# A change to a kernel

A Trainium2 kernel in raw Bass. Each change is traced through the code before it is run; then its result is given, and at the end why.

## The inputs

From the reference program:

~~~python
D_MODEL = 1024
BATCH = 1
SEQ = 1024
DEPTH = 1
DEC_BATCH = 8
DEC_SEQ = 1
PAST_LEN = 2048
PAGE_SIZE = 128
N_HEADS = 4
QK_NOPE = 128
QK_ROPE = 64
V_DIM = 128
Q_RANK = 384
KV_RANK = 256
ATTN_WIDTH = N_HEADS * V_DIM
CONV_WIDTH = D_MODEL - ATTN_WIDTH
CONV_GROUPS = 4
CONV_K = 3
D_MIX = ATTN_WIDTH + CONV_WIDTH
D_IN = Q_RANK + KV_RANK + QK_ROPE + 3 * CONV_WIDTH
PEER_HEADS = 8
PEER_KEYS = 128
PEER_EXPERTS = PEER_KEYS * PEER_KEYS
PEER_DK = 256
PEER_TOPK = 16
PEER_CHUNK = 128
Q_BLOCK = 128
ROPE_THETA = 10000.0
EPS = 1e-6
SM_SCALE = (QK_NOPE + QK_ROPE) ** -0.5
kernel_name = "hymba_mla_shortconv_peer_step"
_drawn_inputs = setup_inputs
def setup_inputs(seed: int = 0) -> dict:
    key = jax.random.key(seed)
    ks = jax.random.split(key, 32)
    n_pages = PAST_LEN // PAGE_SIZE
    in_use = DEC_BATCH * n_pages
    n_pool = in_use + max(1, in_use // 4)
    f32 = jnp.float32
    def nrm(k, shape, scale):
        return jax.random.normal(k, shape, f32) * scale
    def gain(k, shape):
        return 1.0 + 0.02 * jax.random.normal(k, shape, f32)
    page_table = jax.random.permutation(ks[5], n_pool)[:in_use].reshape(DEC_BATCH, n_pages).astype(jnp.int32)
    return {
        "x_prompt": nrm(ks[0], (BATCH, SEQ, D_MODEL), 1.0),
        "x_sample": nrm(ks[1], (DEC_BATCH, DEC_SEQ, D_MODEL), 1.0),
        "cache_ckv": nrm(ks[2], (DEPTH, n_pool, PAGE_SIZE, KV_RANK), 1.0),
        "cache_krope": nrm(ks[3], (DEPTH, n_pool, PAGE_SIZE, QK_ROPE), 1.0),
        "state_conv": nrm(ks[4], (DEPTH, DEC_BATCH, CONV_K - 1, CONV_WIDTH), 1.0),
        "page_table": page_table,
        "g_mix_norm": gain(ks[6], (DEPTH, D_MODEL)),
        "w_in": nrm(ks[7], (DEPTH, D_MODEL, D_IN), D_MODEL ** -0.5),
        "g_q": gain(ks[8], (DEPTH, Q_RANK)),
        "w_uq": nrm(ks[9], (DEPTH, Q_RANK, N_HEADS, QK_NOPE + QK_ROPE), Q_RANK ** -0.5),
        "g_kv": gain(ks[10], (DEPTH, KV_RANK)),
        "w_uk": nrm(ks[11], (DEPTH, KV_RANK, N_HEADS, QK_NOPE), KV_RANK ** -0.5),
        "w_uv": nrm(ks[12], (DEPTH, KV_RANK, N_HEADS, V_DIM), KV_RANK ** -0.5),
        "conv_w": nrm(ks[13], (DEPTH, CONV_K, CONV_WIDTH), CONV_K ** -0.5),
        "g_attn_out": gain(ks[14], (DEPTH, ATTN_WIDTH)),
        "g_conv_out": gain(ks[15], (DEPTH, CONV_WIDTH)),
        "w_o": nrm(ks[16], (DEPTH, D_MIX, D_MODEL), D_MIX ** -0.5),
        "g_ffn_norm": gain(ks[17], (DEPTH, D_MODEL)),
        "w_query": nrm(ks[18], (DEPTH, D_MODEL, PEER_HEADS * PEER_DK), D_MODEL ** -0.5),
        "sub_keys": nrm(ks[19], (DEPTH, 2, PEER_KEYS, PEER_DK // 2), (PEER_DK // 2) ** -0.5),
        "expert_u": nrm(ks[20], (DEPTH, PEER_EXPERTS, D_MODEL), D_MODEL ** -0.5),
        "expert_v": nrm(ks[21], (DEPTH, PEER_EXPERTS, D_MODEL), 0.5),
        "g_final": gain(ks[22], (D_MODEL,)),
    }
def setup_inputs(seed=0):
    import zlib
    import numpy as np
    out = dict(_drawn_inputs(seed))
    spreads = {}
    factors = {'g_q': 2.844,
     'g_attn_out': 30.939,
     'g_conv_out': 24.453,
     'g_final': 22.617,
     'g_ffn_norm': 16.142}
    for name, (base, spread) in spreads.items():
        noise = np.random.default_rng([zlib.crc32(name.encode()), seed]).standard_normal(out[name].shape)
        drawn = base * np.exp(spread * noise) if base else spread * noise
        out[name] = __import__('jax').numpy.asarray(drawn.astype(out[name].dtype))
    for name, factor in factors.items():
        out[name] = (out[name] * factor).astype(out[name].dtype)
    return out
~~~

## The kernel

This version passes the check below. Parts that the changes do not touch are left out, as marked.

~~~python
from collections import namedtuple
from contextlib import ExitStack
import concourse.bass as bass
from concourse import mybir
F32 = mybir.dt.float32
U32 = mybir.dt.uint32
I32 = mybir.dt.int32
ALU = mybir.AluOpType
ACT = mybir.ActivationFunctionType
AX = mybir.AxisListType
P = 128
D = 1024
DC = D // P
SEQ = 1024
TILES = SEQ // P
SB = 8
# ... lines 17 to 19 left out
H = 4
NOPE = 128
ROPE = 64
QR = 384
KV = 256
CW = 512
D_IN = QR + KV + ROPE + 3 * CW
PH = 8
KEYS = 128
TOPK = 16
SLOTS = PH * TOPK
EPS = 1e-6
SCALE = float(NOPE + ROPE) ** -0.5
# ... lines 33 to 43 left out
G = 4
GROUPS = SLOTS // G
RING = 2 * G
# ... lines 47 to 85 stand in the diff
        def sb(name, shape, dt=F32):
            return ctx.enter_context(nc.sbuf_tensor(name, shape, dt))
        on = namedtuple("Events", EVENTS)(*[ctx.enter_context(nc.semaphore(n)) for n in EVENTS])
# ... lines 89 to 93 left out
        F = [ctx.enter_context(nc.psum_tensor(f"front{i}", [P, 512], F32)) for i in range(6)]
        ident = sb("ident", [P, P])
        ones = sb("ones", [P, P])
        rot = sb("rot", [ROPE, ROPE])
        low_keys = sb("low_keys", [P, 512])
# ... lines 99 to 109 left out
        ckv_rows = sb("ckv_rows", [P, TILES, KV])
        ckvT = sb("ckvT", [P, 2, SEQ])
        krT = sb("krT", [ROPE, SEQ])
# ... lines 113 to 116 left out
        pick_cur = sb("pick_cur", [P, SLOTS], U32)
        pick_next = sb("pick_next", [P, SLOTS], U32)
        gate_cur = sb("gate_cur", [P, SLOTS])
        gate_next = sb("gate_next", [P, SLOTS])
        dots = sb("dots", [P, SLOTS])
        gelu = sb("gelu", [P, SLOTS])
        wgt = sb("wgt", [P, SLOTS])
# ... lines 124 to 132 left out
        q_ro = sb("q_ro", [ROPE, H, P])
# ... lines 134 to 147 left out
        picked_ab = sb("picked_ab", [P, 2, PH, TOPK])
        W = [work[:, k * D:(k + 1) * D] for k in range(5)]
        y_t = W[3]
        zb = W[0][:, 512:1024].rearrange("p (c t) -> p c t", c=4)
# ... lines 152 to 158 stand in the diff
        mix_raw, o_lat = mo[:, 0, :], mo[:, 1, :]
        cand = mo[:, :, :].rearrange("p a b -> p (a b)")
        prompt_keys = [ckv_rows[:, :, :], ckvT[:, :, :].rearrange("p c (n r) -> p (c n) r", r=KV)]
# ... lines 162 to 176 left out
        q_lat = all_rows[:, D:2 * D].rearrange("p (c h t) -> p c h t", c=2, h=H)
        q_lat_s = all_rows[:, 3 * 512:3 * 512 + 2 * H * SB].rearrange("p (c h t) -> p c h t", c=2, h=H)
        def small_col(n, w=1, rows=P):
            return small[0:rows, n:n + w]
        (C_SS, C_MS, C_Y, C_T, C_SS2, C_MS2, C_Y2, C_T2, C_SS3, C_MS3, C_Y3, C_T3, C_MAX, C_NMAX,
         C_L, C_RL) = range(16)
        C_PM, C_GM, C_PL, C_PLS, C_LIM = 16, 20, 24, 28, 32
        C_GS, C_GR = 40, 48
        def after(eng, sem, value):
            if isinstance(value, int) and value <= 0:
                return
            eng.wait_ge(sem, value)
        def waited(eng):
            eng.nop(nofuse=True)
        class Own:
            def __init__(self, eng, sem, base):
                self.eng, self.sem, self.base, self.n = eng, sem, base, 0
            def __call__(self, ins, held=False):
                self.n += 1
                ins.then_inc(self.sem, 1)
# ... lines 197 to 204 stand in the diff
            def load_x(f, T, row=0):
                after(sp, on.x1_kept, f)
                waited(sp)
                src = a["x_prompt"][0, bass.ds(row, P), :] if T == P else a["x_sample"].rearrange("b s d -> (b s) d")
# ... lines 209 to 220 left out
            def load_rope(f, T, row=0):
                after(sp, on.q_roped, f)
                waited(sp)
                sp.dma_start(cos_t[:, 0:T], a["c_rope"][0, :, bass.ds(row, T)]).then_inc(on.rope_loaded, 16)
                sp.dma_start(sin_t[:, 0:T], a["c_rope"][1, :, bass.ds(row, T)]).then_inc(on.rope_loaded, 16)
            def load_w(f, k):
                after(sp, on.w_used, f * PIECES + k - WR + 1)
# ... lines 228 to 234 stand in the diff
                    if k == 2:
                        load_rope(f, T, row)
# ... lines 237 to 247 left out
            sp.dma_start(stage_sub.rearrange("p (c n) -> p c n", c=2),
                         a["sub_keys"][0].rearrange("c k d -> k c d")).then_inc(on.sub_loaded, 16)
            sp.dma_start(low_keys[:], a["c_low"].partition_broadcast(P)).then_inc(on.gains_loaded, 16)
            sp.dma_start(g_ffn[:], a["g_ffn_norm"][0].partition_broadcast(P)).then_inc(on.gains_loaded, 16)
# ... lines 252 to 258 stand in the diff
                                     max_val=a["cache_ckv"].shape[1] - 1)
                for dst, src in what:
                    sp.dma_start(dst, a[src][0, bass.ds(page, 1)].rearrange("a k r -> k (a r)"))\
# ... lines 262 to 277 left out
            for b in range(1, SB):
                if b >= 2:
                    sp.wait_ge(on.page_pv, b - 1)
                for n in range(NPAGES):
# ... lines 282 to 288 stand in the diff
                if t == XN2_PLACE:
                    sp.wait_ge(on.u_free, TILES * SLOTS + RING)
                sp.dma_start(SPREAD[t], a["scratch"][t].partition_broadcast(P)).then_inc(on.srow_loaded, 16)
            sp.wait_ge(on.kv_stored, (TILES + 1) * 2 * 16)
# ... lines 293 to 295 left out
        def _(pe):
# ... lines 297 to 313 left out
            def proj_lat(f, T):
                xT = W[4]
                pe.wait_ge(on.xn_kept, f + 1)
                for k in range(3):
                    w = weights(f, k)
                    for m in range(2 * k, min(2 * k + 2, 5)):
                        dst = F[2][:, m * T:(m + 1) * T] if m < 3 else F[3][:, (m - 3) * T:(m - 2) * T]
# ... lines 321 to 324 left out
            def latent_norm(f, T):
# ... lines 326 to 334 left out
            def kv_rows(f, T):
# ... lines 336 to 357 left out
            def q_proj(f, T):
# ... lines 359 to 370 left out
            def q_latent(f, T):
# ... lines 372 to 382 left out
            def head_start(f, h):
# ... lines 384 to 386 left out
                    pe.wait_ge(on.q_roped, f + 1)
                    pe.wait_ge(on.kv_cols_kept, f + 1)
# ... lines 389 to 416 stand in the diff
                pe.wait_ge(on.zb_kept, f + 1)
# ... lines 418 to 423 left out
            def mix_norm(f, T):
# ... lines 425 to 429 left out
            def mix_out(f, T):
                pe.wait_ge(on.mix_normed, f + 1)
                for j in range(N_OUT):
                    w = weights(f, N_IN + j)
                    dst = F[2 + j // 2][0:T, (j % 2) * 256:(j % 2) * 256 + 256]
# ... lines 435 to 438 left out
            def ffn_turn(f, T):
# ... lines 440 to 545 left out
            def stage(f, T, name, n):
                if name == "turn":
                    turn_in(f, T)
                elif name == "latent":
                    proj_lat(f, T)
                elif name == "latent_norm":
                    latent_norm(f, T)
                elif name == "kv_rows":
                    kv_rows(f, T)
                elif name == "z_in":
                    z_group(f, T, 3, 3)
                elif name == "z_gate":
                    z_group(f, T, 5, 4)
                elif name == "conv":
                    conv_gate(f, T)
                elif name == "q_proj":
                    q_proj(f, T)
                elif name == "q_latent":
                    q_latent(f, T)
                elif name == "head":
                    if n > 0:
                        head_end(f, n - 1)
                    if n < H:
                        head_start(f, n)
                    if n > 0:
                        head_values(f, n - 1)
                elif name == "pages":
                    pages_stage(f, n)
                elif name == "attn":
                    attn_out(f, T)
                elif name == "mix_norm":
                    mix_norm(f, T)
                elif name == "mix_out":
                    mix_out(f, T)
                elif name == "ffn_turn":
                    ffn_turn(f, T)
                elif name == "query":
                    if n > 0:
                        query_end(f, T, n - 1)
# ... lines 585 to 604 stand in the diff
                for h in range(H):
                    for c in range(2):
                        last = nc.tensor.transpose(acc[:, h // 2, (h % 2) * KV + c * P:(h % 2) * KV + (c + 1) * P],
                                                   stage_uk[:, c * 512 + h * P:c * 512 + (h + 1) * P], ident[:])
                last.then_inc(on.uk_turned, 1)
            def turn_keys():
# ... lines 611 to 620 left out
                pe.wait_ge(on.uq_loaded, 16)
                pe.wait_ge(on.uv_loaded, 16)
# ... lines 623 to 629 stand in the diff
                elif name == "kv_rows":
# ... lines 631 to 637 stand in the diff
            pe.wait_ge(on.acc_free, TILES)
            for half in range(2):
                nc.tensor.matmul(acc[0:SB, half, :], ident[0:SB, 0:SB], x1_next[0:SB, half * 512:half * 512 + 512],
# ... lines 641 to 649 left out
        def _(act):
# ... lines 651 to 653 left out
            def stage(own, f, T, name, n):
# ... lines 655 to 665 left out
                elif name == "kv_rows":
                    act.wait_ge(on.kv_turned, f + 1)
# ... lines 668 to 675 stand in the diff
                        nc.scalar.copy(krT[:, bass.ds(f * P, P)], kr_t[:, 1, :]).then_inc(on.kv_cols_kept, 1)
                        ckv_out, kr_out = out["new_ckv_prompt"][0, 0, bass.ds(f * P, P)], out["new_krope_prompt"][0, 0, bass.ds(f * P, P)]
                    else:
                        nc.scalar.copy(page_s[0:1, 0:1], ones[0:1, 0:1]).then_inc(on.kv_rows_kept, 1)
# ... lines 680 to 701 left out
                elif name == "q_latent":
                    act.wait_ge(on.qlat_projected, f + 1)
                    for c in range(2):
                        last = nc.scalar.copy((q_lat if T == P else q_lat_s)[:, c, :, :], F[3 + c][:, 0:4 * T].rearrange("p (h t) -> p h t", h=H))
# ... lines 706 to 716 stand in the diff
                        nc.scalar.copy(o_lat.rearrange("p (c h t) -> p c h t", c=2, h=H)[:, :, n - 1, :],
                                       F[4][:, 0:2 * P].rearrange("p (c t) -> p c t", c=2)).then_inc(on.olat_kept, 1)
                elif name == "pages":
# ... lines 720 to 741 left out
                elif name == "query":
                    if n > 0:
                        act.wait_ge(on.key_scores_made, f * PH + n)
                        after(act, on.top_keys_done, f * PH + n - 1)
                        nc.scalar.copy(keys_s[0:T].rearrange("p c k -> p (c k)"), F[1][0:T, 0:2 * KEYS])\
                            .then_inc(on.key_scores_kept, 1)
# ... lines 748 to 756 stand in the diff
            def diag_group(it, g):
                act.wait_ge(on.w_made, it * GROUPS + g + 1)
                act.wait_ge(on.v_free, RING + it * SLOTS + (g - 1) * G)
                for s in range(g * G, (g + 1) * G):
                    nc.scalar.activation(diag[:, s % RING, :], ident2[:], ACT.Copy, scale=wgt[:, s:s + 1]).then_inc(on.diag_made, 1)
# ... lines 762 to 768 stand in the diff
                nc.scalar.activation(total, total, ACT.Square, accum_out=small_col(C_SS3, 1, T)).then_inc(on.acc_free, 1)
            def scale_start(own, it, T):
                act.wait_ge(on.y_ms, it + 1)
                rsqrt_start(own, small_col(C_Y3, 1, T), small_col(C_MS3, 1, T)).then_inc(on.y_rs, 1)
            def store(it, T):
                act.wait_ge(on.y_made, it + 1)
                dst = out["y_prompt"][0, bass.ds(it * P, P)] if T == P else out["y_sample"].rearrange("b s d -> (b s) d")
                act.dma_start(dst, y_t[0:T, :]).then_inc(on.y_stored, 16)
            def lead(it):
                gelu_group(it, 0)
# ... lines 779 to 815 stand in the diff
        @block.vector
        def _(dve):
# ... lines 818 to 844 left out
            def latents(own, f, T):
# ... lines 846 to 858 left out
                for c in range(5):
                    dst = W[1][:, c * T:(c + 1) * T] if c < 3 else ck_t[:, c - 3, 0:T]
# ... lines 861 to 871 left out
            def conv(own, f, T):
# ... lines 873 to 883 left out
            def q_rope(own, f, T):
# ... lines 885 to 892 left out
                v.tensor_tensor(q_ro[:, :, 0:T], q_ro[:, :, 0:T], t, ALU.add).then_inc(on.q_roped, 1)
            def head_start(own, f, h):
                n = f * H + h
                if h == 0:
# ... lines 897 to 916 stand in the diff
                    dve.wait_ge(on.s_new_made, 1)
# ... lines 918 to 951 left out
            def mix_norm(own, f, T):
# ... lines 953 to 962 left out
            def mix_out(own, f, T):
# ... lines 964 to 970 left out
            def ffn_norm(own, f, T):
# ... lines 972 to 991 left out
            def query(own, f, T, h):
# ... lines 993 to 997 left out
                dve.wait_ge(on.top_keys_done, f * PH + h + 1)
                grid = [T, TOPK, TOPK]
                scores = cand[0:T, h * 256:(h + 1) * 256]
                own(v.tensor_tensor(scores.rearrange("p (a b) -> p a b", a=TOPK), sv[0:T, h, 0, :].unsqueeze(2).to_broadcast(grid),
# ... lines 1002 to 1016 stand in the diff
                own(v.tensor_copy(pos_f[0:T, :, hs], pos_ab[0:T, :, hs]))
                for c in range(2):
                    own(v.tensor_tensor(hit[0:T], pos_f[0:T, c, hs].unsqueeze(3).to_broadcast(grid),
# ... lines 1020 to 1043 stand in the diff
                elif name == "turn":
                    keep_turned(f, T)
                elif name == "latent":
                    square_latents(f, T)
                elif name == "latent_norm":
                    latents(own, f, T)
                elif name == "z_gate":
                    conv_in(own, f, T)
                elif name == "conv":
                    conv(own, f, T)
                elif name == "q_latent":
                    q_rope(own, f, T)
                elif name == "head":
                    if n > 0:
                        head_end(own, f, n - 1)
                    if n < H:
                        head_start(own, f, n)
                elif name == "pages":
                    pages_stage(own, n)
                elif name == "attn":
                    square_mix(f, T)
                elif name == "mix_norm":
                    mix_norm(own, f, T)
                elif name == "mix_out":
                    mix_out(own, f, T)
                elif name == "ffn_norm":
                    ffn_norm(own, f, T)
                elif name == "ffn_turn":
                    keep_ffn_turned(f, T)
                elif name == "query":
# ... lines 1074 to 1107 stand in the diff
                mean(small_col(C_MS3, 1, T), small_col(C_SS3, 1, T), D).then_inc(on.y_ms, 1)
            def finalize(own, it, T):
                dve.wait_ge(on.y_ms, it + 1)
                dve.wait_ge(on.y_rs, it + 1)
                sharpen(own, small_col(C_MS3, 1, T), small_col(C_Y3, 1, T), small_col(C_T3, 1, T))
# ... lines 1113 to 1162 stand in the diff
                    dve.wait_ge(on.vec_kept, 1)
                elif name == "latent":
                    dve.wait_ge(on.uk_turned, 1)
# ... lines 1166 to 1168 left out
                elif name == "z_in":
                    dve.wait_ge(on.sub_turned, 1)
                    own(v.tensor_copy(sub_keysT[:].rearrange("p c k -> p (c k)"), acc[:, 0, 0:2 * KEYS]))
                    dve.wait_ge(on.state_turned, 1)
# ... lines 1173 to 1188 stand in the diff
                v.tensor_tensor_reduce(u_ring[:, t, :], u_ring[:, t, :], SPREAD[t], 1.0, 0.0, ALU.mult, ALU.add,
                                       dots[:, t:t + 1]).then_inc(on.s_dots, 1)
            dve.wait_ge(on.s_gelu, 1)
            v.tensor_tensor(s_fan[:].rearrange("p a b -> p (a b)")[:, 0:SB * SB:SB + 1], gelu[:, 0:SB], wgt[:, 0:SB], ALU.mult)\
                .then_inc(on.s_weights, 1)
            total_square(TILES, SB)
# ... lines 1195 to 1209 stand in the diff
                    else:
                        pool.wait_ge(on.v_free, it * SLOTS + s + 1)
# ... lines 1212 to 1224 stand in the diff
            pool.wait_ge(on.u_free, TILES * SLOTS + RING)
            for t in range(SB):
# ... lines 1227 to 1247 left out
    own = np.full((SB, SB), -BIG, f32)
# ... lines 1249 to 1276 left out
~~~

## The check

Each version is built for the chip and then run in the instruction-level simulator with its race detector on. The run must end, and the outputs must be finite and agree with the reference within bounds. A version can fail by a data race, a semaphore race, a deadlock, NaN or inf, wrong values, a read of memory that it has not written, or a refusal by the build. The simulator fills memory that was never written with NaN and refuses most reads of bytes that still belong to an earlier tile. The race detector takes semaphore waits and drains, with what follows from them, as order. Queue order serves between TensorE's matmuls and transposes, except in the row-tile case below; on another engine it does not order a compute instruction's write after an earlier compute instruction's read, whatever the distance. It also counts as data races, when nothing orders them, two engines on one PSUM bank and 32-partition quadrant, reads included; two matmuls from different row tiles of one tiling mode into one bank and quadrant; and two Pool instructions in which different Q7 cores both read or both write the same 16 partitions, the cores being counted from each operand's start partition. A wait on an engine's compute instruction covers its earlier compute instructions. Most reads of SBUF or PSUM bytes last written under another tensor's name are refused, padding included.

## Change 1, to the kernel above

~~~diff
--- before.py
+++ after.py
@@ -47,39 +47,50 @@
 HB = P // 2
 QUARTERS = 4
 QP = NPAGES // QUARTERS
-_FIRST = ["norm", "turn", "latent", "latent_norm", "kv_rows", "z_in", "z_gate", "conv", "q_proj", "q_latent"]
-_LAST = (["attn", "mix_norm", "mix_out", "ffn_norm", "ffn_turn"] + [("query", h) for h in range(PH // 2 + 1)] + [("select", 0)]
-         + [("query", h) for h in range(PH // 2 + 1, PH + 1)] + [("select", 1)])
-STAGES_PROMPT = _FIRST + [("head", h) for h in range(H + 1)] + _LAST
-STAGES_SAMPLE = _FIRST + [("pages", n) for n in range(SB * QUARTERS + QUARTERS)] + _LAST
-def stages_of(T):
-    return [s if isinstance(s, tuple) else (s, 0) for s in (STAGES_PROMPT if T == P else STAGES_SAMPLE)]
-def beside(g, T):
-    stages = stages_of(T)
-    span = GROUPS - 2 if T == P else GROUPS - 1
-    return [s for i, s in enumerate(stages) if i * span // len(stages) == g]
+PARTS = 4
+HP = PH // PARTS
+PG = GROUPS // PARTS
+_FIRST = ["norm", "turn", "latent", "latent_norm", "z_in", "kv_rows", "z_gate", "conv", "q_proj", "q_latent"]
+_MIX = ["attn", "mix_norm", "mix_out", "ffn_norm", "ffn_turn", ("query", 0)]
+_PARTS = [[("query", h + 1) for h in range(p * HP, (p + 1) * HP)] + [("select", p)] for p in range(PARTS)]
+def _named(stages):
+    return [s if isinstance(s, tuple) else (s, 0) for s in stages]
+FRONT = _named(_FIRST + [("head", h) for h in range(H + 1)] + _MIX + _PARTS[0])
+REST = _named(sum(_PARTS[1:], []))
+SAMPLE = _named(_FIRST + [("pages", n) for n in range(SB * QUARTERS + QUARTERS)] + _MIX) + _named(_PARTS[0]) + REST
+def plan(it):
+    if it < TILES - 1:
+        stages = ([(0, P) + s for s in REST] if it == 0 else []) + [(it + 1, P) + s for s in FRONT + REST]
+        span = GROUPS - 2
+    else:
+        stages = [(it + 1, SB) + s for s in SAMPLE]
+        span = GROUPS - 1
+    return [[s for i, s in enumerate(stages) if i * span // len(stages) == g] for g in range(GROUPS)]
+PLAN = [plan(it) for it in range(TILES)]
 LAST = TILES - 1
 def has_pages(stages):
-    return any(name == "pages" for name, n in stages)
+    return any(name == "pages" for f, T, name, n in stages)
 def block_of(s):
     return s % 2
-DVE_FRONT, DVE_PEER, ACT_FRONT, ACT_PEER = 146, 7, 5, 2
-DVE_MOVE = 4
+def long_heads(f):
+    return max(0, f - 4) * H
+def key_blocks(f, half):
+    return min(4, max(0, f + 1 - 4 * half))
 ROW_GMIX, ROW_GQ, ROW_GKV, ROW_GOUT, ROW_CONV, VEC_ROWS = 0, 8, 11, 13, 21, 33
 EVENTS = """
 value_rows_kept values_turned vec_kept uk_kept state_kept vec_loaded consts_ready uk_loaded sub_loaded
-uq_loaded uv_loaded gains_loaded pages_table_loaded vec_turned uk_turned sub_turned zeroed state_loaded
+uq_loaded uv_loaded gains_loaded pages_table_loaded vec_turned uk_turned sub_turned state_loaded
 state_turned x_loaded rope_loaded w_used in_ms in_rs x_scaled x_turned xn_kept lat_kept lat_squared lat_summed
 lat_ms lat_rs cq_normed kv_normed kr_rotated kr_roped kv_turned kv_rows_kept kv_cols_kept kv_stored zin_kept
 z_kept zb_kept conv_done q_projected q_kept qr_rotated q_roped qlat_projected qlat_kept scores_made
 scores_masked max_made exp_made probs_made probs_turned_a probs_turned_b probs_kept_a probs_kept_b pv_made
 olat_kept attn_projected attn_kept mix_squared mix_summed mix_ms mix_rs mix_normed x1_kept ffn_ms ffn_rs
 xn2_made xn2_turned xn2_kept pq_kept key_scores_made key_scores_kept top_keys_done gate_max_made gate_exp_made
-picked picked_moved picks_moved u_free v_free gelu_done w_made diag_made residual_in y_ms y_rs y_made y_stored
+picked picks_moved u_free v_free gelu_done w_made diag_made residual_in y_ms y_rs y_made y_stored
 acc_free score_rows_made score_rows_kept z_tail_turned z_tail_kept conv_stored s_new_made
 s_new_kept page_turned page_kept page_scores_made page_scores_kept page_max_made page_gmax page_gmax_spread
-page_shifted page_exp page_pv srow_stored srow_loaded s_turned s_slots s_dots s_gelu s_weights dve_front
-dve_peer act_front act_peer dve_setup dve_tail
+page_shifted page_exp page_pv srow_stored srow_loaded s_turned s_slots s_dots s_gelu s_weights dve_own
+act_own
 """.split()
 def build(nc, a, out):
     with ExitStack() as ctx:
@@ -152,7 +163,7 @@
         keys_s = W[2][:, 0:2 * KEYS].rearrange("p (c k) -> p c k", c=2)
         pos_f = W[3][:, 4 * SLOTS:6 * SLOTS].rearrange("p (c h k) -> p c h k", c=2, h=PH)
         pos_ab = W[3][:, 6 * SLOTS:8 * SLOTS].bitcast(U32).rearrange("p (c h k) -> p c h k", c=2, h=PH)
-        hit = W[0].rearrange("p (h k a) -> p h k a", h=PH // 2, k=TOPK)
+        hit = W[0][:, 0:HP * TOPK * TOPK].rearrange("p (h k a) -> p h k a", h=HP, k=TOPK)
         top_s = W[3][:, 2 * SLOTS:3 * SLOTS].rearrange("p (h k) -> p h k", h=PH)
         pos_u = W[3][:, 3 * SLOTS:4 * SLOTS].bitcast(U32).rearrange("p (h k) -> p h k", h=PH)
         x1_next, xn2_next = rows_next[:, 0, :], rows_next[:, 1, :]
@@ -197,8 +208,6 @@
                 self.eng.wait_ge(self.sem, self.base + self.n)
                 if held:
                     waited(self.eng)
-            def check(self, count):
-                assert self.n == count, (self.sem, self.n, count)
         block = ctx.enter_context(nc.Block())
         @block.sync
         def _(sp):
@@ -228,7 +237,7 @@
                 n = DC * PIECE_COLS[k]
                 sp.dma_start(w_ring[:, k % WR, 0:n], a["w_pieces"][k, :, 0:n]).then_inc(w_loaded[k % WR], 16)
             def load_tile(f, T):
-                row = sp.snap(f * P)
+                row = f * P
                 load_x(f, T, row)
                 for k in range(PIECES):
                     load_w(f, k)
@@ -252,7 +261,7 @@
             sp.dma_start(g_fin[:], a["g_final"].partition_broadcast(P)).then_inc(on.gains_loaded, 16)
             for k in range(WR, PIECES):
                 load_w(0, k)
-            with sp.Fori(1, TILES) as f:
+            for f in range(1, TILES):
                 load_tile(f, P)
             def load_page(b, n, what):
                 page = sp.value_load(page_table_sb[0:1, b * NPAGES + n:b * NPAGES + n + 1], min_val=0,
@@ -282,7 +291,7 @@
                     load_page(b, n, [(page_rows(b, n), "cache_ckv"), (pages_kr[b % 2][:, n, :], "cache_krope")])
             for k in range(N_IN + WR, PIECES):
                 load_w(TILES, k)
-            sp.wait_ge(on.picked, TILES + 1)
+            sp.wait_ge(on.picked, PARTS * (TILES + 1))
             sp.dma_start(a["scratch"], xn2_next[0:SB, :]).then_inc(on.srow_stored, 16)
             sp.wait_ge(on.srow_stored, 16)
             for t in sorted(range(SB), key=lambda t: t == XN2_PLACE):
@@ -389,28 +398,33 @@
                 else:
                     pe.wait_ge(on.scores_masked, n)
                 for half in range(2):
-                    ks = slice(half * 512, half * 512 + 512)
+                    ks = slice(half * 512, half * 512 + key_blocks(f, half) * P)
+                    if ks.stop == ks.start:
+                        continue
+                    dst = F[half][:, 0:ks.stop - ks.start]
                     for c in range(2):
-                        nc.tensor.matmul(F[half][:, :], q_lat[:, c, h, :], ckvT[:, c, ks], start=(c == 0), stop=False)
-                    last = nc.tensor.matmul(F[half][:, :], q_ro[:, h, :], krT[:, ks], start=False, stop=True)
+                        nc.tensor.matmul(dst, q_lat[:, c, h, :], ckvT[:, c, ks], start=(c == 0), stop=False)
+                    last = nc.tensor.matmul(dst, q_ro[:, h, :], krT[:, ks], start=False, stop=True)
                 last.then_inc(on.scores_made, 1)
             def head_end(f, h):
                 n = f * H + h
                 pe.wait_ge(on.probs_made, n + 1)
-                for j in range(4):
-                    last = nc.tensor.transpose(F[2][:, j * P:(j + 1) * P], W[0][:, j * P:(j + 1) * P], ident[:])
-                last.then_inc(on.probs_turned_a, 1)
-                for j in range(4):
-                    last = nc.tensor.transpose(F[3][:, j * P:(j + 1) * P], W[0][:, (4 + j) * P:(5 + j) * P], ident[:])
-                last.then_inc(on.probs_turned_b, 1)
+                for half in range(2):
+                    for j in range(key_blocks(f, half)):
+                        last = nc.tensor.transpose(F[2 + half][:, j * P:(j + 1) * P], W[0][:, (4 * half + j) * P:(4 * half + j + 1) * P], ident[:])
+                    if key_blocks(f, half):
+                        last.then_inc(on.probs_turned_b if half else on.probs_turned_a, 1)
             def head_values(f, h):
                 n = f * H + h
                 pe.wait_ge(on.probs_kept_a, n + 1)
-                pe.wait_ge(on.probs_kept_b, n + 1)
+                if key_blocks(f, 1):
+                    pe.wait_ge(on.probs_kept_b, long_heads(f) + h + 1)
+                if h:
+                    pe.wait_ge(on.olat_kept, n)
                 for c in range(2):
-                    for j in range(TILES):
+                    for j in range(f + 1):
                         last = nc.tensor.matmul(F[4][:, c * P:(c + 1) * P], ckv_rows[:, j, c * P:(c + 1) * P],
-                                                W[1][:, j * P:(j + 1) * P], start=(j == 0), stop=(j == TILES - 1))
+                                                W[1][:, j * P:(j + 1) * P], start=(j == 0), stop=(j == f))
                 last.then_inc(on.pv_made, 1)
             def attn_out(f, T):
                 pe.wait_ge(on.olat_kept, (f + 1) * H if T == P else TILES * H + SB)
@@ -585,20 +599,19 @@
                     if n < PH:
                         query_start(f, T, n)
             def turn_picks():
-                pe.wait_ge(on.picked, TILES + 1)
+                pe.wait_ge(on.picked, PARTS * (TILES + 1))
                 nc.tensor.transpose(F[0][:, 0:SB], picked_ab[0:SB, 0, :, :].rearrange("p h k -> p (h k)"), ident[0:SB, 0:SB])
                 nc.tensor.transpose(F[0][:, SB:2 * SB], gate_next[0:SB, :], ident[0:SB, 0:SB]).then_inc(on.s_turned, 1)
             def tile(it, T):
-                for g in range(GROUPS):
-                    stages = beside(g, T)
+                for g, stages in enumerate(PLAN[it]):
                     before = 1 if has_pages(stages) else len(stages)
-                    for name, n in stages[:before]:
-                        stage(it + 1, T, name, n)
+                    for s in stages[:before]:
+                        stage(*s)
                     if T != P and g == GROUPS - 1:
                         turn_picks()
                     v_group(it, g)
-                    for name, n in stages[before:]:
-                        stage(it + 1, T, name, n)
+                    for s in stages[before:]:
+                        stage(*s)
             def turn_weights():
                 pe.wait_ge(on.uk_loaded, 16)
                 pe.wait_ge(on.vec_kept, 1)
@@ -623,7 +636,7 @@
             pe.wait_ge(on.consts_ready, 7 * 16)
             pe.wait_ge(on.vec_loaded, 6 * 16)
             nc.tensor.transpose(acc[:, 0, 0:VEC_ROWS], stage_vec, ident[0:VEC_ROWS, 0:VEC_ROWS]).then_inc(on.vec_turned, 1)
-            for name, n in stages_of(P):
+            for name, n in FRONT:
                 stage(0, P, name, n)
                 if name == "latent":
                     turn_weights()
@@ -631,7 +644,7 @@
                     turn_keys()
             pe.wait_ge(on.state_kept, 1)
             residual(0)
-            with pe.Fori(0, TILES - 1) as it:
+            for it in range(TILES - 1):
                 tile(it, P)
                 residual(it + 1)
             tile(TILES - 1, SB)
@@ -668,8 +681,6 @@
                     after(act, on.kv_stored, f * 2 * 16)
                     own(nc.scalar.copy(kv_rows_t[0:T, :], F[2][0:T, 0:KV + ROPE]))
                     if T == P:
-                        if isinstance(f, int):
-                            act.wait_ge(on.zeroed, 3)
                         nc.scalar.copy(ckv_rows[:, bass.ds(f, 1), :].rearrange("p a r -> p (a r)"), F[2][:, 0:KV])\
                             .then_inc(on.kv_rows_kept, 1)
                         nc.scalar.copy(ckvT[:, :, bass.ds(f * P, P)], ck_t[:, :, :])
@@ -706,11 +717,13 @@
                     last.then_inc(on.qlat_kept, 1)
                 elif name == "head":
                     if n > 0:
-                        act.wait_ge(on.probs_turned_b, f * H + n)
-                        nc.scalar.copy(W[1][:, 512:1024], F[3][:, :]).then_inc(on.probs_kept_b, 1)
+                        if key_blocks(f, 1):
+                            act.wait_ge(on.probs_turned_b, long_heads(f) + n)
+                            nc.scalar.copy(W[1][:, 512:(f + 1) * P], F[3][:, 0:key_blocks(f, 1) * P]).then_inc(on.probs_kept_b, 1)
                     if n < H:
                         act.wait_ge(on.max_made, f * H + n + 1)
-                        nc.scalar.activation(W[0], W[0], ACT.Exp, bias=small_col(C_NMAX), scale=SCALE,
+                        keys = W[0][:, 0:(f + 1) * P]
+                        nc.scalar.activation(keys, keys, ACT.Exp, bias=small_col(C_NMAX), scale=SCALE,
                                              accum_out=small_col(C_L)).then_inc(on.exp_made, 1)
                     if n > 0:
                         act.wait_ge(on.pv_made, f * H + n)
@@ -748,9 +761,10 @@
                     if n < PH:
                         act.wait_ge(on.w_used, f * PIECES + N_IN + N_OUT + n + 1)
                         nc.scalar.copy(W[3][:, 0:2 * T], F[0][:, 0:2 * T]).then_inc(on.pq_kept, 1)
-                elif name == "select" and n == 1:
-                    act.wait_ge(on.gate_max_made, f + 1)
-                    nc.scalar.activation(gate_next[0:T, :], gate_next[0:T, :], ACT.Exp).then_inc(on.gate_exp_made, 1)
+                elif name == "select":
+                    act.wait_ge(on.gate_max_made, f * PARTS + n + 1)
+                    gates = gate_next[0:T, n * HP * TOPK:(n + 1) * HP * TOPK]
+                    nc.scalar.activation(gates, gates, ACT.Exp).then_inc(on.gate_exp_made, 1)
             def gelu_group(it, g):
                 act.wait_ge(on.u_free, it * SLOTS + (g + 1) * G + RING)
                 nc.scalar.activation(gelu[:, g * G:(g + 1) * G], dots[:, g * G:(g + 1) * G], ACT.Gelu).then_inc(on.gelu_done, 1)
@@ -762,7 +776,7 @@
             def evacuate(own, it, T):
                 total = acc[0:T].rearrange("p a n -> p (a n)")
                 act.wait_ge(on.v_free, RING + ((it + 1) * SLOTS if T == P else TILES * SLOTS + 1))
-                act.wait_ge(on.picked, it + 2 if T == P else TILES + 1)
+                act.wait_ge(on.picked, PARTS * (min(it + 1, TILES) + 1))
                 act.wait_ge(on.y_stored, (it + 1) * 16)
                 waited(act)
                 own(nc.scalar.copy(y_t[0:T, :], total))
@@ -779,37 +793,30 @@
                 gelu_group(it, 1)
                 diag_group(it, 0)
             def tile(it, T):
-                own = Own(act, on.act_front, (it + 1) * ACT_FRONT)
-                for g in range(GROUPS):
+                for g, stages in enumerate(PLAN[it]):
                     if g and T == P and g + 1 < GROUPS:
                         gelu_group(it, g + 1)
                     if g:
                         diag_group(it, g)
-                    for name, n in beside(g, T):
-                        stage(own, it + 1, T, name, n)
+                    for s in stages:
+                        stage(own, *s)
                     if g and T != P and g + 1 < GROUPS:
                         gelu_group(it, g + 1)
-                if T == P:
-                    own.check(ACT_FRONT)
-                own2 = Own(act, on.act_peer, it * ACT_PEER)
-                evacuate(own2, it, P)
-                scale_start(own2, it, P)
-                own2.check(ACT_PEER)
+                evacuate(own, it, P)
+                scale_start(own, it, P)
                 if T == P:
                     lead(it + 1)
                 store(it, P)
-            own = Own(act, on.act_front, 0)
+            own = Own(act, on.act_own, 0)
             act.wait_ge(on.consts_ready, 7 * 16)
-            for name, n in stages_of(P):
+            for name, n in FRONT:
                 stage(own, 0, P, name, n)
-            own.check(ACT_FRONT)
             lead(0)
-            with act.Fori(0, TILES - 1) as it:
+            for it in range(TILES - 1):
                 tile(it, P)
             tile(TILES - 1, SB)
             act.wait_ge(on.s_dots, SB)
             nc.scalar.activation(gelu[:, 0:SB], dots[:, 0:SB], ACT.Gelu).then_inc(on.s_gelu, 1)
-            own = Own(act, on.act_peer, TILES * ACT_PEER)
             evacuate(own, TILES, SB)
             scale_start(own, TILES, SB)
             store(TILES, SB)
@@ -897,20 +904,24 @@
                     own(v.tensor_copy(small_col(C_LIM), q_limit[:, bass.ds(f, 1)]))
                     own(v.tensor_scalar(small_col(C_LIM + 1), small_col(C_LIM), -512 * BIG, None, ALU.add))
                 dve.wait_ge(on.scores_made, n + 1)
+                keys = W[0][:, 0:(f + 1) * P]
                 for half in range(2):
-                    last = v.scalar_tensor_tensor(out=W[0][:, half * 512:half * 512 + 512], in0=low_keys[:],
-                                                  scalar=small_col(C_LIM + half), in1=F[half][:, :], op0=ALU.add, op1=ALU.min)
+                    w = key_blocks(f, half) * P
+                    if w:
+                        last = v.scalar_tensor_tensor(out=W[0][:, half * 512:half * 512 + w], in0=low_keys[:, 0:w],
+                                                      scalar=small_col(C_LIM + half), in1=F[half][:, 0:w], op0=ALU.add, op1=ALU.min)
                 last.then_inc(on.scores_masked, 1)
                 dve.wait_ge(on.scores_masked, n + 1)
-                own(v.tensor_reduce(small_col(C_MAX), W[0], AX.X, ALU.max))
+                own(v.tensor_reduce(small_col(C_MAX), keys, AX.X, ALU.max))
                 v.tensor_scalar(small_col(C_NMAX), small_col(C_MAX), -SCALE, None, ALU.mult).then_inc(on.max_made, 1)
                 dve.wait_ge(on.exp_made, n + 1)
                 own(v.reciprocal(small_col(C_RL), small_col(C_L)))
-                v.tensor_scalar(W[0], W[0], small_col(C_RL), None, ALU.mult).then_inc(on.probs_made, 1)
+                v.tensor_scalar(keys, keys, small_col(C_RL), None, ALU.mult).then_inc(on.probs_made, 1)
             def head_end(own, f, h):
                 n = f * H + h
+                w = key_blocks(f, 0) * P
                 dve.wait_ge(on.probs_turned_a, n + 1)
-                v.tensor_copy(W[1][:, 0:512], F[2][:, :]).then_inc(on.probs_kept_a, 1)
+                v.tensor_copy(W[1][:, 0:w], F[2][:, 0:w]).then_inc(on.probs_kept_a, 1)
             def pages_stage(own, n):
                 b, q = divmod(n, QUARTERS)
                 if n == 0:
@@ -1002,15 +1013,15 @@
                                     sv[0:T, h, 1, :].unsqueeze(1).to_broadcast(grid), ALU.add), held=True)
                 own(top16(own, top_s[0:T, h, :], scores, pos_u[0:T, h, :]))
             def spread_blocks(dst, src, first, end):
-                pairs = dst[:, :].rearrange("p (q j) -> p q j", j=2)
+                to = dst[:, :].rearrange("p (q j) -> p q j", j=2)
+                by = src[:, :].rearrange("p (q i) -> p q i", i=2)
                 for i in range(2):
                     for j in range(2):
-                        last = v.tensor_copy(pairs[i * HB:(i + 1) * HB, first:end, j],
-                                             src[j * HB:(j + 1) * HB, i * HB + first:i * HB + end])
+                        last = v.tensor_copy(to[i * HB:(i + 1) * HB, first:end, j], by[j * HB:(j + 1) * HB, first:end, i])
                 return last
-            def look_up(own, T, half):
-                hs = slice(half * PH // 2, (half + 1) * PH // 2)
-                grid = [T, PH // 2, TOPK, TOPK]
+            def look_up(own, T, part):
+                hs = slice(part * HP, (part + 1) * HP)
+                grid = [T, HP, TOPK, TOPK]
                 own(v.tensor_copy(si[0:T, hs], si_u[0:T, hs]))
                 own(v.tensor_scalar(pos_ab[0:T, 0, hs], pos_u[0:T, hs], 4, None, ALU.logical_shift_right))
                 own(v.tensor_scalar(pos_ab[0:T, 1, hs], pos_u[0:T, hs], TOPK - 1, None, ALU.bitwise_and))
@@ -1020,24 +1031,31 @@
                                         iota16[0:T].unsqueeze(1).unsqueeze(1).to_broadcast(grid), ALU.is_equal))
                     own(v.tensor_tensor(hit[0:T], hit[0:T], si[0:T, hs, c].unsqueeze(2).to_broadcast(grid), ALU.mult))
                     own(v.tensor_reduce(picked_ab[0:T, c, hs], hit[0:T], AX.X, ALU.add))
-            def select(own, f, T):
-                gates = gate_next[0:T, :].rearrange("p (h k) -> p h k", h=PH)
-                v.tensor_tensor(gates, top_s[0:T], top_s[0:T, :, 0:1].to_broadcast([T, PH, TOPK]), ALU.subtract)\
+            def move_gates(f, part):
+                after(dve, on.w_made, (f - 1) * GROUPS + (part + 1) * PG if f else 0)
+                return spread_blocks(gate_cur, gate_next, part * HB // PARTS, (part + 1) * HB // PARTS)
+            def move_picks(f, part):
+                after(dve, on.v_free, RING + (f - 1) * SLOTS + (part + 1) * SLOTS // PARTS if f else 0)
+                spread_blocks(pick_cur, pick_next, part * HB // PARTS, (part + 1) * HB // PARTS).then_inc(on.picks_moved, 1)
+            def select(own, f, T, part):
+                hs = slice(part * HP, (part + 1) * HP)
+                gates = gate_next[0:T, :].rearrange("p (h k) -> p h k", h=PH)[:, hs]
+                v.tensor_tensor(gates, top_s[0:T, hs], top_s[0:T, hs, 0:1].to_broadcast([T, HP, TOPK]), ALU.subtract)\
                     .then_inc(on.gate_max_made, 1)
-                look_up(own, T, 1)
-                dve.wait_ge(on.gate_exp_made, f + 1)
-                total = small_col(C_GS, PH, T)
+                look_up(own, T, part)
+                dve.wait_ge(on.gate_exp_made, f * PARTS + part + 1)
+                total = small_col(C_GS, HP, T)
                 own(v.tensor_reduce(total, gates, AX.X, ALU.add))
-                own(v.reciprocal(small_col(C_GR, PH, T), total))
-                own(v.tensor_tensor(gates, gates, small_col(C_GR, PH, T).unsqueeze(2).to_broadcast([T, PH, TOPK]), ALU.mult))
-                dst = pick_next[0:T, :].rearrange("p (h k) -> p h k", h=PH) if T == P else picked_ab[0:T, 0]
-                v.scalar_tensor_tensor(out=dst, in0=picked_ab[0:T, 0], scalar=float(KEYS), in1=picked_ab[0:T, 1],
+                own(v.reciprocal(small_col(C_GR, HP, T), total))
+                own(v.tensor_tensor(gates, gates, small_col(C_GR, HP, T).unsqueeze(2).to_broadcast([T, HP, TOPK]), ALU.mult))
+                dst = (pick_next[0:T, :].rearrange("p (h k) -> p h k", h=PH) if T == P else picked_ab[0:T, 0])[:, hs]
+                v.scalar_tensor_tensor(out=dst, in0=picked_ab[0:T, 0, hs], scalar=float(KEYS), in1=picked_ab[0:T, 1, hs],
                                        op0=ALU.mult, op1=ALU.add).then_inc(on.picked, 1)
-                dve.wait_ge(on.picked, f + 1)
-                if T == P:
-                    if not isinstance(f, int):
-                        dve.wait_ge(on.v_free, f * SLOTS - SLOTS // 2 + RING)
-                    spread_blocks(pick_cur, pick_next, 0, HB // 2).then_inc(on.picked_moved, 1)
+                dve.wait_ge(on.picked, f * PARTS + part + 1)
+                if T == P and (f == 0 or part < PARTS - 1):
+                    assert f == 0 or weighed[0] >= (f - 1) * GROUPS + (part + 1) * PG
+                    own(move_gates(f, part))
+                    move_picks(f, part)
             def stage(own, f, T, name, n):
                 if name == "norm":
                     norm_in(own, f, T)
@@ -1074,34 +1092,28 @@
                     if n > 0:
                         query(own, f, T, n - 1)
                 elif name == "select":
-                    if n == 0:
-                        look_up(own, T, 0)
-                    else:
-                        select(own, f, T)
+                    select(own, f, T, n)
             def dot_group(it, g, first=0, end=G):
                 for r in range(first, end):
                     slot = (g % 2) * G + r
                     dve.wait_ge(u_loaded[slot], (it * (GROUPS // 2) + g // 2 + 1) * 16)
                     v.tensor_tensor_reduce(u_ring[:, slot, :], u_ring[:, slot, :], xn2_cur[:, block_of(r), :], 1.0, 0.0, ALU.mult, ALU.add,
                                            dots[:, g * G + r:g * G + r + 1]).then_inc(on.u_free, 1)
+            weighed = [0]
             def weigh_group(it, g):
                 dve.wait_ge(on.gelu_done, it * GROUPS + g + 1)
                 s = slice(g * G, (g + 1) * G)
                 v.tensor_tensor(wgt[:, s], gelu[:, s], gate_cur[:, s], ALU.mult).then_inc(on.w_made, 1)
+                weighed[0] = it * GROUPS + g + 1
             def move_on(own, f):
-                if not isinstance(f, int):
-                    dve.wait_ge(on.w_made, f * GROUPS)
+                if f:
+                    own(move_gates(f, PARTS - 1))
                     dve.wait_ge(on.u_free, f * SLOTS + RING)
-                own(spread_blocks(gate_cur, gate_next, 0, HB))
                 for i in range(2):
                     for j in range(2):
                         last = v.tensor_copy(xn2_cur[i * HB:(i + 1) * HB, j, :], xn2_next[j * HB:(j + 1) * HB, :])
                         if i or j:
                             own(last)
-            def move_picks(f):
-                if not isinstance(f, int):
-                    dve.wait_ge(on.v_free, f * SLOTS + RING)
-                spread_blocks(pick_cur, pick_next, HB // 2, HB).then_inc(on.picks_moved, 1)
             def total_square(it, T):
                 dve.wait_ge(on.acc_free, it + 1)
                 waited(dve)
@@ -1113,50 +1125,43 @@
                 v.scalar_tensor_tensor(out=y_t[0:T, :], in0=y_t[0:T, :], scalar=small_col(C_Y3, 1, T), in1=g_fin[0:T, :],
                                        op0=ALU.mult, op1=ALU.mult).then_inc(on.y_made, 1)
             def tile(it, T):
-                own = Own(dve, on.dve_front, (it + 1) * DVE_FRONT)
-                for g in range(GROUPS):
-                    stages = beside(g, T)
+                for g, stages in enumerate(PLAN[it]):
                     half = G // 2 if has_pages(stages) else G
                     if g and g + 1 < GROUPS:
                         dot_group(it, g + 1, 0, half)
                     if g:
                         weigh_group(it, g)
                     before = 1 if has_pages(stages) else len(stages)
-                    for name, n in stages[:before]:
-                        stage(own, it + 1, T, name, n)
+                    for s in stages[:before]:
+                        stage(own, *s)
                     if g and g + 1 < GROUPS:
                         dot_group(it, g + 1, half, G)
-                    for name, n in stages[before:]:
-                        stage(own, it + 1, T, name, n)
+                    for s in stages[before:]:
+                        stage(own, *s)
                 if T == P:
-                    own.check(DVE_FRONT)
-                own2 = Own(dve, on.dve_peer, it * DVE_PEER + DVE_MOVE)
-                if T == P:
-                    move_on(own2, it + 1)
+                    move_on(own, it + 1)
                     dot_group(it + 1, 0)
                     total_square(it, P)
                     dot_group(it + 1, 1)
                     weigh_group(it + 1, 0)
-                    finalize(own2, it, P)
-                    move_picks(it + 1)
-                    own2.check(DVE_PEER)
+                    finalize(own, it, P)
+                    move_picks(it + 1, PARTS - 1)
                 else:
                     dve.wait_ge(on.s_turned, 1)
                     v.tensor_copy(s_pick[:], F[0][:, 0:SB]).then_inc(on.s_slots, 1)
-                    own2(v.tensor_copy(wgt[:, 0:SB], F[0][:, SB:2 * SB]))
+                    own(v.tensor_copy(wgt[:, 0:SB], F[0][:, SB:2 * SB]))
                     total_square(it, P)
-                    finalize(own2, it, P)
-            own = Own(dve, on.dve_setup, 0)
+                    finalize(own, it, P)
+            own = Own(dve, on.dve_own, 0)
             own(v.memset(z_ext[:, :, 0:2], 0.0))
             v.memset(s_fan[:], 0.0).then_inc(on.u_free, RING)
             v.memset(gelu[:], 0.0).then_inc(on.v_free, RING)
             v.memset(dots[:], 0.0).then_inc(on.y_stored, 16)
             dve.wait_ge(on.consts_ready, 7 * 16)
-            front = Own(dve, on.dve_front, 0)
-            for name, n in stages_of(P):
+            for name, n in FRONT:
                 if name == "head" and n == 0:
                     dve.wait_ge(on.gains_loaded, 3 * 16)
-                stage(front, 0, P, name, n)
+                stage(own, 0, P, name, n)
                 if name == "norm":
                     dve.wait_ge(on.vec_turned, 1)
                     v.tensor_copy(vec_cols[:], acc[:, 0, 0:VEC_ROWS]).then_inc(on.vec_kept, 1)
@@ -1173,16 +1178,13 @@
                     for k in range(2):
                         last = v.tensor_copy(z_s[:, :, k, :], acc[:, 1, 0:8 * SB].rearrange("p (c b k) -> p c b k", c=4, k=2)[:, :, :, k])
                     last.then_inc(on.state_kept, 1)
-            front.check(DVE_FRONT)
-            move_on(Own(dve, on.dve_peer, 0), 0)
-            move_picks(0)
+            move_on(own, 0)
             dot_group(0, 0)
             dot_group(0, 1)
             weigh_group(0, 0)
-            with dve.Fori(0, TILES - 1) as it:
+            for it in range(TILES - 1):
                 tile(it, P)
             tile(TILES - 1, SB)
-            own = Own(dve, on.dve_tail, 0)
             dve.wait_ge(on.srow_loaded, SB * 16)
             for t in range(SB):
                 dve.wait_ge(u_loaded[t], (TILES * (GROUPS // 2) + 1) * 16)
@@ -1195,15 +1197,12 @@
             finalize(own, TILES, SB)
         @block.gpsimd
         def _(pool):
-            pool.memset(ckv_rows[:], 0.0).then_inc(on.zeroed, 1)
-            pool.memset(ckvT[:], 0.0).then_inc(on.zeroed, 1)
-            pool.memset(krT[:], 0.0).then_inc(on.zeroed, 1)
             def gather(table, ring, slot, loaded, pick):
                 pool.indirect_dma_start(ring[:, slot, :], None, a[table][0],
                                         bass.IndirectOffsetOnAxis(ap=pick, axis=0)).then_inc(loaded[slot], 16)
             def gather_group(it, g, table, ring, loaded):
-                if g * G == SLOTS // 2:
-                    pool.wait_ge(on.picks_moved, it + 1)
+                if g % PG == 0:
+                    pool.wait_ge(on.picks_moved, it * PARTS + g // PG + 1)
                 for s in range(g * G, (g + 1) * G):
                     if table == "expert_u":
                         pool.wait_ge(on.u_free, it * SLOTS + s + 1)
@@ -1212,13 +1211,12 @@
                     waited(pool)
                     gather(table, ring, s % RING, loaded, pick_cur[:, s:s + 1])
             def tile(it):
-                pool.wait_ge(on.picked_moved, it + 1)
                 gather_group(it, 0, "expert_u", u_ring, u_loaded)
                 for g in range(GROUPS):
                     if g + 1 < GROUPS:
                         gather_group(it, g + 1, "expert_u", u_ring, u_loaded)
                     gather_group(it, g, "expert_v", v_ring, v_loaded)
-            with pool.Fori(0, LAST) as it:
+            for it in range(LAST):
                 tile(it)
             tile(LAST)
             pool.wait_ge(on.s_slots, 1)
~~~

### Trace

1. Hunks in order.
- Stage lists: `PARTS = 4`, `HP = 2`, `PG = 8`. `z_in` now precedes `kv_rows`. `FRONT` has 24 stages, `REST` 9. `PLAN[0]` is REST of tile 0 plus FRONT+REST of tile 1. Semaphores `zeroed` and `picked_moved` go, and the own-counters merge into `dve_own` and `act_own`.
- `hit` shrinks to W[0][:, 0:512].
- `Own.check` is removed.
- SP: `row = f * P`, Python loop, `picked` wait 36.
- PE heads: scores, transposes and values cover f+1 key blocks; new wait on `olat_kept`.
- PE `turn_picks` waits for 36; `tile` runs from `PLAN`; the prologue runs `FRONT`.
- ACT: `zeroed` wait removed, narrowed copy and Exp, Exp of gates per part, `evacuate` wait, one `own`.
- DVE: narrowed mask, `spread_blocks` re-indexed, per-part `select`, `move_gates`, `move_picks`, `move_on`, one `own`.
- Pool: three memsets removed, `picks_moved` waited every 8 groups.

2. Removed memsets. Does any printed read touch unwritten key memory? `head_start` reads `ckvT[:, c, ks]` and `krT[:, ks]`. f=0: half 0 is 0:128, half 1 is skipped. f=4: 0:512 and 512:640. f=7: 0:512 and 512:1024. ACT writes columns f*P..(f+1)*P per tile, and PE waits `kv_cols_kept, f + 1`. `head_values` reads `ckv_rows[:, j]` for j ≤ f. All lie within written blocks. The wait tying that read to `kv_rows_kept` is not printed; the `ckv_rows` copy precedes the `krT` copy on ACT, so `kv_cols_kept` covers it. The `zeroed` wait goes together with its increments. The page stage's use of `prompt_keys` is left out.

3. `probs_turned_b` and `probs_kept_b` counts. `key_blocks(f, 1)` is nonzero from f=4. Increments are 4 per tile from f=4. PE at f=4, h=0 waits 0+0+1 = 1; ACT waits `long_heads(4) + 1` = 1. At f=7, h=3: 12+3+1 = 16, and four tiles give 16. The counts agree. ACT copies W[1][:, 512:640] from F[3][:, 0:128] at f=4, equal widths.

4. Dropped waits for f<4. ACT's wait on `probs_turned_b` at f*H+n used to order PE stage n after ACT's F[4] copy indirectly. Does `head_values(f, h)` overwrite F[4] while the `o_lat` copy of head h-1 runs? `pe.wait_ge(on.olat_kept, n)` with n = f*H+h closes that. For h=0 the previous tile's `attn_out` waited `olat_kept, (f + 1) * H`. ACT's Exp on W[0] follows `max_made`. DVE's mask write into W[0] follows `scores_made`, whose matmuls come after the transposes of the previous head, so that wait covers the W[0] reads. DVE's W[1] write follows `probs_turned_a`, which comes after the previous `head_values` on PE. F[2] is rewritten after `probs_made`, a DVE instruction later than the F[2] copy. No gap appears here.

5. `picked` totals. Each `select` increments once: 4 per tile, 9 tiles, 36. `evacuate` it=0 waits 4*2 = 8, produced within `PLAN[0]`. it=7 waits 36, it=8 waits 4*(8+1) = 36. All are reachable. `gate_max_made` and `gate_exp_made` use f*4+part+1 on both engines.

6. The build assert, `weighed[0] >= (f - 1) * GROUPS + (part + 1) * PG`. For it=0 there are 42 stages, span 30. Tile 1's selects sit at i = 32, 35, 38, giving g = 960//42 = 22, 25, 27; `weighed` is 23, 26, 28 against 8, 16, 24. For it from 1 to 6 there are 33 stages: i = 23, 26, 29 give g = 20, 23, 26; `weighed` offsets 21, 24, 27 against 8, 16, 24. It holds each time.

7. Deadlock at it=0. Tile 0's REST selects are i = 2, 5, 8: g = 60//42 = 1, 150//42 = 3, 240//42 = 5. Pool needs `picks_moved` 2, 3, 4 at groups 8, 16, 24, which is later. Value 1 comes from `select(0, 0)` in the prologue, before `dot_group(0, 0)`. For f≥1, `move_picks(f, 2)` at g=26 waits `v_free` ≥ 8+(f-1)*128+96, meaning groups 0..23 consumed. Those need `w_made` through group 23, already issued. `move_picks(it + 1, 3)` comes after `weigh_group(it + 1, 0)`, which needs only part 0. `picks_moved` arrives in order 4f+1..4f+4. No cycle is found.

8. `spread_blocks` indices. Part p writes `to[:, 16p:16p+16, j]`, which is slots 32p..32p+32, groups 8p..8p+8. It reads `by[:, 16p:16p+16, i]`, source columns 32p..32p+32, heads 2p and 2p+1. These are the columns `select(part)` just wrote. Destination (i*64+r, 2q+j) holds token j*64+r, and `xn2_cur[:, block_of(r)]` holds token j*64+r for j = s%2. Gates and picks use the same map, so they stay paired. Each copy has one SBUF input with stepped free dims, as before.

9. Order around `pick_cur` and `gate_cur`. The source writes are covered by `dve.wait_ge(on.picked, ...)`, and the gate product by `own`. `move_gates` overwrites `gate_cur` after the `w_made` wait that covers the weigh reads of those columns. `move_picks` overwrites after `v_free` shows the matching V slots consumed; U gathers precede through dots, gelu and weights. For f=0 these are first writes. The next overwrite of `gate_next` and `pick_next` comes after many `own` waits on DVE, which cover the earlier spreads. `move_gates(f, 3)` in `move_on` reads `gate_next` before the next tile's stages, and is wrapped in `own`. `move_picks(it + 1, 3)` is followed by the `own` waits of the next `norm`.

10. `small_col(C_GS, HP)` and `C_GR` are now rewritten per part. The reads are inside `own`, so each completes before the next write. `hit` in W[0] is likewise written and read only under `own`. The selects now fall between queries 2|3, 4|5 and 6|7. `pos_f`, `pos_ab`, `top_s` occupy W[3] columns 256 onward; the ACT query copy writes W[3][:, 0:256]. These are disjoint.

11. Tile 0's REST inside `PLAN[0]`. `move_on(own, 0)` reads `xn2_next` before REST, and `residual(0)` precedes it on PE. Queries use, among others, F[0], F[1], W[2] and W[3]; tile 1's `norm` follows `select(0, 3)` at the same relative place as for later tiles. `y_t` is W[3], written by `evacuate` only after `picked` ≥ 8. `lead(0)` needs dots of groups 0 and 1, both issued after `move_on`.

12. `z_in` before `kv_rows`. `z_group(f, T, 3, 3)` bodies and `kv_rows` on PE are left out, so bank reuse of F[3] against `latents` cannot be traced. In the prologue, DVE after `z_in` waits `sub_turned` and `state_turned`, while PE runs `turn_keys` after `kv_rows`. PE's `kv_rows` needs the `latent_norm` results, which DVE issues before that wait, so the printed lines form no cycle. Weight pieces keep their order if `kv_rows` uses none; its body is unseen.

13. Merged counters. One `Own` per engine counts monotonically in emission order, which is valid now that every loop is unrolled in Python. `dve_own` reaches roughly 9×170 plus the page stages; the Trainium skill does not say that a semaphore value limit lies there. The sample's `select` skips both moves because T ≠ P.

14. Weighing. No printed line gives a certain fault: counts match, the assert holds, and reads stay within written blocks. The residual risk is a race from the `z_in`/`kv_rows` swap in unseen lines. The riskiest printed new access is the per-part overwrite of `pick_cur` under live gathers, closed by `after(dve, on.v_free, RING + (f - 1) * SLOTS + (part + 1) * SLOTS // PARTS ...)`. The forecast is a pass.

Verdict before the run: it passes the check (chance of passing: 62 in 100).

### Result

The version passed the check. It also gave the right result on a Trainium2 chip.

## Why change 1 passed

A near version failed with a data race:

~~~text
RaceCondition: Single-core race (core 0)
WRITE(gate_cur) without proper synchronization with prior op READ(gate_cur) which is DVE instruction #891, but this WRITE is only synchronized with DVE instructions through #890.
Prior Instruction I-17876 : DVE TensorTensor wait:S[gelu_done]>=31 out=[dt.float32@wgt_set+120:[[128, 128], [1, 4]]] in=[dt.float32@gelu_set+120:[[128, 128], [1, 4]], dt.float32@gate_cur_set+120:[[128, 128], [1, 4]]] op=AluOpType.mult  update:S[w_made]++1
Current Instruction I-17879 : DVE TensorCopy out=[dt.float32@gate_cur_set+96:[[128, 64], [2, 16]]] in=[dt.float32@gate_next_set+96:[[128, 64], [2, 16]]] 
~~~

From that version to this one:

~~~diff
--- before.py
+++ after.py
@@ -1032,5 +1032,6 @@
                     own(v.tensor_tensor(hit[0:T], hit[0:T], si[0:T, hs, c].unsqueeze(2).to_broadcast(grid), ALU.mult))
                     own(v.tensor_reduce(picked_ab[0:T, c, hs], hit[0:T], AX.X, ALU.add))
-            def move_gates(part):
+            def move_gates(f, part):
+                after(dve, on.w_made, (f - 1) * GROUPS + (part + 1) * PG if f else 0)
                 return spread_blocks(gate_cur, gate_next, part * HB // PARTS, (part + 1) * HB // PARTS)
             def move_picks(f, part):
@@ -1054,5 +1055,5 @@
                 if T == P and (f == 0 or part < PARTS - 1):
                     assert f == 0 or weighed[0] >= (f - 1) * GROUPS + (part + 1) * PG
-                    own(move_gates(part))
+                    own(move_gates(f, part))
                     move_picks(f, part)
             def stage(own, f, T, name, n):
@@ -1107,5 +1108,6 @@
             def move_on(own, f):
                 if f:
-                    own(move_gates(PARTS - 1))
+                    own(move_gates(f, PARTS - 1))
+                    dve.wait_ge(on.u_free, f * SLOTS + RING)
                 for i in range(2):
                     for j in range(2):
~~~

The weakest place is the per-part overwrite of `gate_cur`. `weigh_group` reads `gate_cur[:, s]` on DVE, and `move_gates` rewrites those columns on the same engine. The check does not count queue order on VectorE as ordering a compute instruction's write after an earlier compute instruction's read, so a wait or an explicit drain is required. The removed `dve.wait_ge(on.w_made, f * GROUPS)` in `move_on` gave it before this change; now `after(dve, on.w_made, (f - 1) * GROUPS + (part + 1) * PG if f else 0)` does.

The near version's `move_gates(part)` lacked that line. I-17876 waits `gelu_done>=31` and reads `gate_cur` columns 120 to 123: `weigh_group(0, 30)`. I-17879 writes from column 96, step 2, count 16, on 64 partitions: the first copy of part 3 (`to[0:64, 48:64, 0]`, columns 96 to 126), issued from `move_on(own, 1)`. The columns overlap at 120 and 122, and the message shows the write synchronized only through #890, one short of the read, #891.

With the line, f=1 and part 3 give 0 + 4·8 = 32, the increment of `weigh_group(0, 31)`, which covers group 30 too. The assert on `weighed[0]` shows only that the weighs were issued earlier, and for f≥1 it does not run for part 3. The near version on a chip: not run.

The trace in hindsight. The forecast was right. Step 9 decided it: "`move_gates` overwrites `gate_cur` after the `w_made` wait" names the line whose absence raced in the near version. Step 14 ranked `pick_cur` riskiest; the demonstrated fault was on `gate_cur`, in the `move_gates` call of `move_on`, which step 9's general sentence covers. Step 4 names the wrong wait for the old order on F[4]: ACT's wait on `probs_turned_b` orders ACT after PE, and it was PE's removed unconditional `pe.wait_ge(on.probs_kept_b, n + 1)` that held `head_values` behind ACT's earlier `o_lat` copy; its conclusion about `olat_kept` stands. Step 7's g=26 for `move_picks(f, 2)` holds only from f=2; for f=1 it is 27, as step 6 found. Step 8's "as before" is wrong for the input of the copies, which had unit step before this change. The other group numbers of steps 6 and 7 and the totals 16 and 36 recount correctly. Steps 2 (`prompt_keys`), 11 and 12 rested on left-out lines, and step 13's "roughly 9×170" was an estimate. The pass settles the `z_in`/`kv_rows` swap and the merged counters for the check; the chip run gave the right result.

To carry over. When a whole-buffer refill on VectorE is split into parts and moved, check that each part's write is preceded by a wait whose value reaches the last earlier read of those columns, including reads on the same engine, for which an explicit drain serves too. A build-time assert on issue order is not such a wait.
